# A change to a kernel

A Trainium2 kernel in Tile. Each change is traced through the code before it is run; then its result is given, and at the end why.

## The inputs

From the reference program:

~~~python
D_MODEL = 1024
BATCH = 1
SEQ = 256
DEPTH = 2
N_MEM = 256
HEAD_DIM = 64
MIX_WIDTH = 3 * D_MODEL // 4
MIX_HEADS = MIX_WIDTH // HEAD_DIM
MEM_WIDTH = D_MODEL - MIX_WIDTH
MEM_HEADS = 4
MEM_HEAD_DIM = MEM_WIDTH // MEM_HEADS
DECAY_LORA = 64
AAA_LORA = 64
GATE_LORA = 128
LORA_TOTAL = DECAY_LORA + AAA_LORA + GATE_LORA
RWKV_COLS = 3 * MIX_WIDTH + LORA_TOTAL
CHUNK = 128
GMLP_GROUPS = MIX_HEADS
D_FF = 11 * D_MODEL // 4
N_EXPERTS = 8
TOP_K = 2
N_A = (DEPTH + 1) // 2
N_B = DEPTH // 2
RMS_EPS = 1e-6
GN_EPS = 64e-5
LN_EPS = 1e-5
kernel_name = "hybrid_rwkv7_gmlp_memxattn_moe"
_drawn_inputs = setup_inputs
def setup_inputs(seed: int = 0) -> dict:
    key = jax.random.key(seed)
    ks = iter(jax.random.split(key, 40))
    nrm = lambda shape, scale: jax.random.normal(next(ks), shape, jnp.float32) * scale
    gain = lambda shape: 1.0 + nrm(shape, 0.02)
    d = D_MODEL
    return {
        "x": nrm((BATCH, SEQ, d), 1.0),
        "mem": nrm((BATCH, N_MEM, d), 1.0),
        "mem_norm_g": gain((d,)),
        "norm1_g": gain((DEPTH, d)),
        "w_kv_mem": nrm((DEPTH, d, 2 * MEM_WIDTH), d ** -0.5),
        "w_out": nrm((DEPTH, d, d), d ** -0.5),
        "norm2_g": gain((DEPTH, d)),
        "rwkv_w_in": nrm((N_A, d, RWKV_COLS + MEM_WIDTH), d ** -0.5),
        "rwkv_mu": jax.random.uniform(next(ks), (N_A, RWKV_COLS), jnp.float32, 0.0, 1.0),
        "rwkv_w0": jax.random.uniform(next(ks), (N_A, MIX_WIDTH), jnp.float32, -5.0, -0.5),
        "rwkv_w2": nrm((N_A, DECAY_LORA, MIX_WIDTH), 0.5 * DECAY_LORA ** -0.5),
        "rwkv_a0": nrm((N_A, MIX_WIDTH), 0.1),
        "rwkv_a2": nrm((N_A, AAA_LORA, MIX_WIDTH), AAA_LORA ** -0.5),
        "rwkv_g2": nrm((N_A, GATE_LORA, MIX_WIDTH), GATE_LORA ** -0.5),
        "rwkv_k_k": 0.85 + nrm((N_A, MIX_WIDTH), 0.05),
        "rwkv_k_a": 1.0 + nrm((N_A, MIX_WIDTH), 0.05),
        "rwkv_r_k": nrm((N_A, MIX_HEADS, HEAD_DIM), 0.1),
        "rwkv_lnx_w": gain((N_A, MIX_WIDTH)),
        "rwkv_lnx_b": nrm((N_A, MIX_WIDTH), 0.02),
        "ffn_w_gu": nrm((N_A, d, 2 * D_FF), d ** -0.5),
        "ffn_w_down": nrm((N_A, D_FF, d), D_FF ** -0.5),
        "gmlp_w_in": nrm((N_B, d, 2 * MIX_WIDTH + MEM_WIDTH), d ** -0.5),
        "gmlp_v_ln_g": gain((N_B, MIX_WIDTH)),
        "gmlp_v_ln_b": nrm((N_B, MIX_WIDTH), 0.02),
        "gmlp_w_s": nrm((N_B, GMLP_GROUPS, CHUNK, CHUNK), 0.5 * CHUNK ** -0.5),
        "gmlp_b_s": 1.0 + nrm((N_B, GMLP_GROUPS, CHUNK), 0.02),
        "moe_router": nrm((N_B, d, N_EXPERTS), d ** -0.5),
        "moe_w_gu": nrm((N_B, N_EXPERTS, d, 2 * D_FF), d ** -0.5),
        "moe_w_down": nrm((N_B, N_EXPERTS, D_FF, d), D_FF ** -0.5),
        "final_norm_g": gain((d,)),
    }
def setup_inputs(seed=0):
    import zlib
    import numpy as np
    out = dict(_drawn_inputs(seed))
    spreads = {}
    factors = {'mem_norm_g': 3.955,
     'gmlp_v_ln_g': 78.681,
     'gmlp_v_ln_b': 64.0,
     'final_norm_g': 25.167,
     'rwkv_lnx_w': 9.791,
     'rwkv_lnx_b': 9.857,
     'gmlp_b_s': 24.333,
     'norm2_g': 4.217}
    for name, (base, spread) in spreads.items():
        noise = np.random.default_rng([zlib.crc32(name.encode()), seed]).standard_normal(out[name].shape)
        drawn = base * np.exp(spread * noise) if base else spread * noise
        out[name] = __import__('jax').numpy.asarray(drawn.astype(out[name].dtype))
    for name, factor in factors.items():
        out[name] = (out[name] * factor).astype(out[name].dtype)
    return out
~~~

## The kernel

This version passes the check below. Parts that the changes do not touch are left out, as marked.

~~~python
import math
from contextlib import ExitStack
import concourse.bass as bass
import concourse.tile as tile
from concourse import mybir
from concourse._compat import with_exitstack
F32 = mybir.dt.float32
F32R = mybir.dt.float32r
I32 = mybir.dt.int32
U32 = mybir.dt.uint32
AF = mybir.ActivationFunctionType
ALU = mybir.AluOpType
AX = mybir.AxisListType
PSUM = bass.MemoryType.PSUM
D = 1024
T = 256
KD = D // 128
MIX = 768
NB = MIX // 128
DFF = 2816
KF = DFF // 128
NE = 8
CH = 64
NC = T // CH
NM = NB * NC
# ... lines 26 to 35 left out
        self.ap, self.at, at = ap, {}, 0
# ... lines 37 to 54 left out
def trunk(ctx: ExitStack, tc: tile.TileContext, a: dict, out: bass.AP, dbg=None, full=True):
# ... lines 56 to 59 left out
    ctx.enter_context(tc.manual_schedule(engines={mybir.EngineType.SP}))
    const = ctx.enter_context(tc.tile_pool(name="const", bufs=1))
    small = ctx.enter_context(tc.tile_pool(name="small", bufs=2))
    ps0 = ExitStack()
    md = ctx.enter_context(tc.tile_pool(name="md", bufs=1))
    sqp = ps0.enter_context(tc.tile_pool(name="sqp", bufs=5))
    psA = ps0.enter_context(tc.tile_pool(name="psA", bufs=2, space=PSUM))
    psB = ps0.enter_context(tc.tile_pool(name="psB", bufs=2, space=PSUM))
    psC = ps0.enter_context(tc.tile_pool(name="psC", bufs=3, space=PSUM))
# ... lines 69 to 72 left out
    mm_bank = lambda: bank(psB, "mm")
    acc_bank = lambda: bank(psC, "acc")
    sum_bank = lambda: bank(psD, "sum")
    def mm(o, l, r, start, stop, loose=False):
        pe.matmul(o, l, r, start=start, stop=stop, skip_group_check=loose)
    f256 = lambda name: sqp.tile([128, T], F32, name=name, tag="f256")
    f512 = lambda name: sqp.tile([128, 2, T], F32, name=name, tag="f512", bufs=3)
    flat = lambda t: t.rearrange("p a b -> p (a b)")
    pair = lambda p: p.rearrange("p (a t) -> p a t", a=2)
# ... lines 82 to 95 left out
    class Stream:
# ... lines 97 to 100 left out
        def fetch(self, src):
            n1, n2 = src.shape[1], src.shape[2]
# ... lines 103 to 113 left out
        def fetch_cols(self, w, c0, n):
            if self.early:
                return self.early.pop(0)
            return [self.fetch(v) for v in w.cols(c0, n)]
        def part(self, v):
            n1, n2 = v.shape[1], v.shape[2]
# ... lines 120 to 127 left out
        def blocks(self, w, c0, n):
            vs = self.fetch_cols(w, c0, n)
            kk = vs[0].shape[1]
            width = min(n, max(128, self.size // kk))
            step = self.size // width
            for c in range(0, n, width):
                parts = [self.part(v[:, k:k + step, c:c + width]) for v in vs for k in range(0, kk, step)]
                for j in range(0, width, 128):
                    yield [[part[i][:, k, j:j + 128] for part in parts for k in range(step)] for i in range(2)]
# ... lines 137 to 165 left out
    def lin_cm(o, w, x):
        for k in range(KD):
            mm(o, w[0][k], x[0][k], k == 0, False)
            mm(o, w[1][k], x[0][k], False, False)
            mm(o, w[0][k], x[1][k], False, k == KD - 1)
    def lin_tm(o, w, x, t0, more=False):
        for k in range(KD):
# ... lines 173 to 175 left out
            mm(o, xh, w[1][k], False, k == KD - 1, more)
    def banks_cm(ws_, w, c0, n, x, piece=512, between=False):
        p = None
        pieces = (ws_.blocks(w, c, min(piece, c0 + n - c)) for c in range(c0, c0 + n, piece))
        for j, u in enumerate(u for blocks_ in pieces for u in blocks_):
            if j % 2 == 0:
                p = lin_bank()
            lin_cm(p[:, (j % 2) * T:(j % 2) * T + T], u, x)
            if j % 2 == 1:
                yield p
            elif between:
                yield None
    def ahead(items):
        items = iter(items)
        now = next(items)
        for after in items:
            yield now
            now = after
        yield now
    blocks = lambda t: [t[:, k, :] for k in range(t.shape[1])]
    def split(hi, lo, src, scale=None):
        if scale is None:
            act.activation(hi, src, AF.Copy)
            dve.tensor_tensor(lo, src, hi.bitcast(F32), op=ALU.subtract)
        else:
            act.activation(hi, src, AF.Copy, scale=scale)
            dve.scalar_tensor_tensor(lo, src, scale, hi.bitcast(F32), op0=ALU.mult, op1=ALU.subtract)
    def rstd_of(pool_, ss, n, eps, name):
        r = pool_.tile(list(ss.shape), F32, name=name, tag=name)
        dve.tensor_scalar(r, ss, 1.0 / n, eps, op0=ALU.mult, op1=ALU.add)
# ... lines 206 to 208 left out
    def new_n(pl):
        return (blocks(pl.tile([128, KD, T], F32R, name="nh", tag="nh")),
                blocks(pl.tile([128, KD, T], F32R, name="nl", tag="nl")))
    w0stack = ExitStack()
    raw0 = raw_buffer(w0stack, "raw0", 2048)
    ws = Stream(w0stack, "0", 512, [raw0], 4, "left")
    rl = w0stack.enter_context(tc.tile_pool(name="rl", bufs=1))
    bstack = ExitStack()
    rb = bstack.enter_context(tc.tile_pool(name="rb", bufs=1))
    astack = ExitStack()
    ra = astack.enter_context(tc.tile_pool(name="ra", bufs=1))
    ws.raws.append(lambda: ra.tile([128, NM * 2 * CH], F32, name="rawa", tag="ba"))
    x_tm = md.tile([128, 2, D], F32, name="x_tm", tag="x2")
    x_n = rb.tile([128, 2, D], F32, name="x_n", tag="vT")
    m_tm = md.tile([128, 2, D], F32, name="m_tm", tag="kv")
    scr = rl.tile([128, 2, D], F32, name="scr", tag="BK0")
    for c in range(2):
        sp.dma_start(x_tm[:, c, :], a["x"][0, c * 128:c * 128 + 128, :])
    rows = [("mem_norm_g", a["mem_norm_g"], 8), ("norm1_g", a["norm1_g"], 16),
            ("rwkv_mu", a["rwkv_mu"], 20), ("rwkv_w0", a["rwkv_w0"], 6), ("rwkv_a0", a["rwkv_a0"], 6),
            ("rwkv_k_k", a["rwkv_k_k"], 6), ("rwkv_k_a", a["rwkv_k_a"], 6), ("rwkv_r_k", a["rwkv_r_k"], 6),
            ("rwkv_lnx_w", a["rwkv_lnx_w"], 6), ("rwkv_lnx_b", a["rwkv_lnx_b"], 6), ("norm2_g", a["norm2_g"], 16)]
    ngain, nrows = 24, sum(n for _, _, n in rows)
    early = rl.tile([128, 2048], F32, name="early", tag="rawb")
    w2a2, cmask = early[:, :MIX], early[:, MIX:MIX + T]
    grow, prow = early[:ngain, 1024:1152], early[:nrows - ngain, 1152:1280]
    col = {}
    at = 0
    for i, (name, ap, n) in enumerate(rows):
# ... lines 238 to 243 left out
    wr = const.tile([128, KD, NE], F32, name="wr")
    pool.dma_start(wr, a["moe_router"][0].rearrange("(k p) e -> p k e", p=128))
    g2 = rb.tile([128, MIX], F32, name="g2")
    pool.dma_start(g2, a["rwkv_g2"][0])
    KT, VM = [], []
    pcol = const.tile([128, nrows], F32, name="pcol")
    P = lambda name, b: pcol[:, col[name] + b:col[name] + b + 1]
    omu = const.tile([128, 20], F32, name="omu")
    oka = const.tile([128, 6], F32, name="oka")
    def rms(src, scr, both):
        ss = small.tile([128, 2], F32, name="ss", tag="ss")
        act.activation(scr[:, 0, :], src[:, 0, :], AF.Square, accum_out=ss[:, 0:1])
        if both:
# ... lines 257 to 261 left out
    def turned(src, k, mm_bank):
        p = pair(mm_bank())
# ... lines 264 to 267 left out
    def normed(src, r, scaled, gain, n, mm_bank):
        for c in range(2):
            dve.tensor_scalar(scaled[:, c, :], src[:, c, :], r[:, c:c + 1], None, op0=ALU.mult)
        for k in range(0, KD, 2):
            p = turned(scaled, k, mm_bank)
            for i in range(2):
                if len(n) == 1:
                    act.activation(n[0][k + i], p[:, i, :], AF.Copy, scale=P(gain[0], gain[1] + k + i))
                else:
                    split(n[0][k + i], n[1][k + i], p[:, i, :], P(gain[0], gain[1] + k + i))
    class Norm:
        def __init__(self, gain, n):
            self.gain, self.n = gain, n
        def add(self, k, src):
            split(self.n[0][k], self.n[1][k], src, P(self.gain[0], self.gain[1] + k))
        def squares(self, k, total):
            sq = f512("sqn") if k else total
            act.activation(sq, xT[:, k:k + 2, :], AF.Square)
            if k:
                dve.tensor_tensor(total, total, sq, op=ALU.add)
            if k == KD - 2:
                self.p = mm_bank()
# ... lines 290 to 292 left out
        def scale(self, pl, ss=None):
            r = rstd_of(small, self.p[:, 0:2] if ss is None else ss, D, 1e-6, "rs")
            p = mm_bank()
            for c in range(2):
                pe.transpose(p[:, c * 128:c * 128 + 128], r[:, c:c + 1].to_broadcast([128, 128]), ident)
            rows_ = pl.tile([128, T], F32, name="rows")
            act.activation(rows_, p[:, :T], AF.Copy)
            return r, rows_[:, None, :].to_broadcast([128, 2, T])
    def mem_kv(ws_, i, mh):
        for p in banks_cm(ws_, laid("w_kv_mem", i), 0, 256, mh, 256):
            act.activation(flat(KT[i]), p, AF.Copy)
        yield
        w = ws.cols(laid("w_kv_mem", i), 256, 256)
        p = pair(lin_bank())
        for m in range(2):
            lin_tm(p[:, m, :], w, mh, m * 128)
        act.activation(VM[i], p, AF.Copy)
    def mem_attn(i, qT, hi, lo, bank, sum_bank, tile, pr, together):
        st = small.tile([128, 4, 2, 3], F32, name="st", tag="st")
        prs, po = {}, [None]
        def scores(h):
            half = slice(64 * (h % 2), 64 * (h % 2) + 64)
            prs[h] = pr(h)
            p = pair(bank())
            for c in range(2):
                mm(p[:, c, :], qT[half, h // 2, c * 128:c * 128 + 128], KT[i][half, h // 2, :], True, True)
            dve.tensor_reduce(st[:, h, :, 0], p, axis=AX.X, op=ALU.max)
            dve.tensor_scalar(st[:, h, :, 0], st[:, h, :, 0], -0.125, None, op0=ALU.mult)
            for c in range(2):
                act.activation(prs[h][:, c, :], p[:, c, :], AF.Exp, bias=st[:, h, c, 0:1], scale=0.125,
# ... lines 323 to 328 left out
        def values(h):
# ... lines 330 to 332 left out
            p = pair(bank())
# ... lines 334 to 337 left out
            act.activation(pT, p, AF.Copy)
# ... lines 339 to 342 left out
        for f, h in ([(f, h) for f in (scores, values) for h in range(4)] if together else
                     [(f, h) for h in range(4) for f in (scores, values)]):
            f(h)
            yield
    def some(pieces, n):
        for _ in range(n):
            next(pieces, None)
    preload(AF.Sqrt)
    p = acc_bank()
    for _ in range(14):
        mm(p[:, :128], ones, ones, True, True)
    pg = mm_bank()
    pe.transpose(pg[:, :ngain], grow, ident[:ngain, :ngain])
    dve.tensor_copy(pcol[:, :ngain], pg[:, :ngain])
    n1f = ra.tile([128, KD, T], F32, name="n1f", tag="kr")
    normed(x_tm, rms(x_tm, scr, True), x_n, ("norm1_g", 0), [blocks(n1f)], mm_bank)
    bones = const.tile([128, 128], F32, name="bones")
    pool.memset(bones, 0.0)
    pool.memset(bones[0:64, 0:64], 1.0)
    pool.memset(bones[64:128, 64:128], 1.0)
    cent = rl.tile([128, 128], F32, name="cent")
    dve.scalar_tensor_tensor(cent, bones, -1.0 / 64, ident, op0=ALU.mult, op1=ALU.add)
    gmask = rl.tile([128, 128], F32, name="gmask")
    for s in range(2):
        h = slice(64 * s, 64 * s + 64)
        dve.tensor_scalar(gmask[h, 0:64], jp[h, 64 * s:64 * s + 64], 0.0, None, op0=ALU.is_gt)
        dve.tensor_scalar(gmask[h, 64:128], jp[h, 64 * s:64 * s + 64], 0.0, None, op0=ALU.is_ge)
    pool.memset(cmask, 1.0)
    pool.memset(cmask[:, 0:T:CH], 0.0)
    pg = mm_bank()
    pe.transpose(pg[:, :nrows - ngain], prow, ident[:nrows - ngain, :nrows - ngain])
    dve.tensor_copy(pcol[:, ngain:], pg[:, :nrows - ngain])
    dve.tensor_scalar(omu, pcol[:, col["rwkv_mu"]:col["rwkv_mu"] + 20], -1.0, 1.0, op0=ALU.mult, op1=ALU.add)
    dve.tensor_scalar(oka, pcol[:, col["rwkv_k_a"]:col["rwkv_k_a"] + 6], -1.0, 1.0, op0=ALU.mult, op1=ALU.add)
    dve.tensor_tensor(wr, wr, pcol[:, col["norm2_g"] + KD:col["norm2_g"] + 2 * KD, None].to_broadcast([128, KD, NE]),
                      op=ALU.mult)
    w_in = laid("rwkv_w_in", 0)
    def lerp(dst, ps, j):
        act.activation(dst, ps, AF.Copy, scale=omu[:, j:j + 1])
        dve.scalar_tensor_tensor(dst[:, 1:], ps[:, :T - 1], P("rwkv_mu", j), dst[:, 1:], op0=ALU.mult, op1=ALU.add)
    n1 = []
    def split_n1():
        n1.extend(md.tile([128, KD, T], F32R, name=n, tag=n) for n in ("nh", "nl"))
        for k in range(0, KD, 2):
# ... lines 387 to 411 stand in the diff
                if done:
                    done(p)
                yield p
            return products()
        return begin
    def mem_keys(i):
        def begin():
            us = list(ws.blocks(laid("w_kv_mem", i), 0, 256))
            def products():
                p = lin_bank()
                for j in range(2):
                    lin_cm(p[:, j * T:j * T + T], us[j], mh)
                    if j == 0:
                        yield None
                act.activation(flat(KT[i]), p, AF.Copy)
                yield p
            return products()
        return begin
    def mem_values(i):
        def begin():
            w = ws.cols(laid("w_kv_mem", i), 256, 256)
            def products():
                p = pair(lin_bank())
                for m in range(2):
                    lin_tm(p[:, m, :], w, mh, m * 128)
                    if m == 0:
                        yield None
                act.activation(VM[i], p, AF.Copy)
                yield p
# ... lines 441 to 443 left out
    def mem_rows():
        def begin():
            def turns():
                mh.extend(new_n(md))
                for c in range(2):
                    dve.tensor_scalar(m_tm[:, c, :], m_tm[:, c, :], rm[:, c:c + 1], None, op0=ALU.mult)
                for k in range(0, KD, 2):
                    p = turned(m_tm, k, lin_bank)
                    for i in range(2):
                        split(mh[0][k + i], mh[1][k + i], p[:, i, :], P("mem_norm_g", k + i))
                    if k == KD - 2:
                        kv = md.tile([128, 8, T], F32, name="kv", tag="kv")
                        for i in range(2):
                            KT.append(kv[:, 4 * i:4 * i + 2, :])
                            VM.append(kv[:, 4 * i + 2:4 * i + 4, :])
                    yield None
            return turns()
        return begin
    rawb = lambda: rl.tile([128, 2048], F32, name="rawb", tag="rawb")
    def values_of(i):
        def done(p):
            for j in range(2):
# ... lines 466 to 474 stand in the diff
    lora = rb.tile([128, 2, T], F32, name="lora")
    p = whole_bank()
    for c in range(2):
        sp.dma_start(m_tm[:, c, :], a["mem"][0, c * 128:c * 128 + 128, :])
    for j in range(2):
        lerp(lora[:, j, :], p[:, j * T:(j + 1) * T], 18 + j)
    act.activation(lora[0:64, 0, :], lora[0:64, 0, :], AF.Tanh)
    act.activation(lora[:, 1, :], lora[:, 1, :], AF.Sigmoid)
    pack = ra.tile([128, 4, NB, T], F32, name="pack", tag="pack")
    cum, PD, av, am = [pack[:, i] for i in range(4)]
    for b in range(0, NB, 2):
        p, pa = mm_bank(), acc_bank()
        for j in range(2):
            c = slice((b + j) * 128, (b + j) * 128 + 128)
            mm(p[:, j * T:j * T + T], w2a2[0:64, c], lora[0:64, 0, :], True, True)
            mm(pa[:, j * T:j * T + T], w2a2[64:128, c], lora[64:128, 0, :], True, True)
        for j in range(2):
            sg = f256("sg")
            act.activation(sg, p[:, j * T:j * T + T], AF.Sigmoid, bias=P("rwkv_w0", b + j))
            act.activation(av[:, b + j, :], pa[:, j * T:j * T + T], AF.Sigmoid, bias=P("rwkv_a0", b + j))
            dve.tensor_tensor_scan(cum[:, b + j, :], cmask, sg, 0.0, op0=ALU.mult, op1=ALU.add)
            dve.tensor_scalar(am[:, b + j, :], av[:, b + j, :], P("rwkv_k_a", b + j), oka[:, b + j:b + j + 1],
                              op0=ALU.mult, op1=ALU.add)
    act.activation(PD, cum, AF.Exp, scale=-EM)
    PC = rb.tile([128, NB, NC], F32, name="PC")
    pool.tensor_copy(PC, PD.rearrange("p b (c j) -> p b c j", c=NC)[:, :, :, CH - 1])
    act.activation(cum, cum, AF.Exp, scale=EM)
    dve.tensor_tensor(am, am, cum, op=ALU.mult)
    dve.tensor_tensor(av, av, cum, op=ALU.mult)
    AR = rb.tile([128, NB, NC, 2, CH], F32, name="AR")
    BKs = [rl.tile([128, n, NC, 3, CH], F32, name="BK", tag=f"BK{i}") for i, n in enumerate((4, 2))]
    BK = [t[:, b] for t in BKs for b in range(t.shape[1])]
    bv = rb.tile([128, NB, T], F32, name="bv")
    c4 = lambda t, b: t[:, b, :].rearrange("p (c j) -> p c j", c=NC)
    sel2 = bones[:, 0:128:64]
    def per_head(o, r, n):
        ex = f512("ex")
        act.activation(flat(ex)[:, :128 * n].rearrange("p (h d) -> p h d", d=64),
                       r[:, :, None].to_broadcast([128, 2 * n, 64]), AF.Copy)
        for j in range(n):
            pe.transpose(o[:, j, :], flat(ex)[:, 128 * j:128 * j + 128], ident)
    kstack = ExitStack()
    kp = kstack.enter_context(tc.tile_pool(name="kp", bufs=2))
    for i in range(3):
        p = whole_bank()
        pn = acc_bank()
        nk = small.tile([128, 2, 2, 2], F32, name="nk", tag="nk")
        kT = kp.tile([128, 2, T], F32, name="kT", tag="kT")
        for j in range(2):
            b = 2 * i + j
            lerp(kT[:, j, :], p[:, j * T:(j + 1) * T], 6 + b)
            sq = f256("sqk")
            act.activation(sq, kT[:, j, :], AF.Square, scale=P("rwkv_k_k", b))
            for c in range(2):
                mm(pn[:, 4 * j + 2 * c:4 * j + 2 * c + 2], sq[:, c * 128:c * 128 + 128], sel2, True, True)
        nk_ = nk.rearrange("p a b c -> p (a b c)")
        dve.tensor_scalar(nk_, pn[:, :8], 1e-24, None, op0=ALU.max)
        act.activation(nk_, nk_, AF.Sqrt)
        dve.reciprocal(nk_, nk_)
        p = mm_bank()
        per_head(p.rearrange("p (n t) -> p n t", n=4), nk_, 4)
        for j in range(2):
            b = 2 * i + j
            kk = f256("kk")
            dve.scalar_tensor_tensor(kk, kT[:, j, :], P("rwkv_k_k", b), p[:, j * T:j * T + T],
                                     op0=ALU.mult, op1=ALU.mult)
            kk = kk.rearrange("p (c j) -> p c j", c=NC)
            dve.scalar_tensor_tensor(AR[:, b, :, 0, 1:], kk[:, :, 1:], -1.0, c4(PD, b)[:, :, :CH - 1],
                                     op0=ALU.mult, op1=ALU.mult)
            act.activation(AR[:, b, :, 0, 0], kk[:, :, 0], AF.Copy, scale=-1.0)
            dve.tensor_tensor(BK[b][:, :, 0, :], kk, c4(av, b), op=ALU.mult)
# ... lines 546 to 553 stand in the diff
    rat = astack.enter_context(tc.tile_pool(name="rat", bufs=1))
    TT = rat.tile([128, NM, CH], F32, name="TT")
    W = rat.tile([128, NB, NC, CH], F32, name="W")
    sstack = ExitStack()
    rs_ = sstack.enter_context(tc.tile_pool(name="rs", bufs=1))
    banks2 = lambda: [acc_bank().rearrange("p (m c) -> p m c", c=32) for _ in range(2)]
    ND = rs_.tile([128, 32, 32], F32, name="ND", tag="ND")
    GM = flat(W.rearrange("p b c j -> p (b c) j"))[:, :NM * 32].rearrange("p (m i) -> p m i", i=32)
    top16 = rs_.tile([128, 1], F32, name="top16")
    pool.memset(ND[:, NM:], 0.0)
    pool.memset(GM[:, :, 0:16], 0.0)
    pool.memset(top16, 0.0)
    for r in range(0, 128, 32):
        pool.memset(top16[r:r + 16], 1.0)
    NL = rs_.tile([128, 32, 32], F32, name="NL", tag="NL")
    TL = TT.rearrange("p m i -> p (m i)")[:, :1024].rearrange("p (i j) -> p i j", i=32)
    prod = rs_.tile([128, 512], F32, name="prod", tag="prod")
    pool.memset(TL, 0.0)
    pool.memset(flat(TL)[:, 0:1024:33], 1.0)
    pn = banks2()
    for b in range(NB):
        for c in range(NC):
            m = b * NC + c
            for s, q, r in quads:
                h, k = halves[s], slice(32 * q, 32 * q + 32)
                mm(pn[m // 16][r, m % 16, :], BK[b][h, c, 0, k], AR[h, b, c, 0, k], True, True)
    for p, (m0, m1) in zip(pn, runs):
        act.activation(ND[:, m0:m1], p[:, :m1 - m0], AF.Copy)
        act.activation(GM[:, m0:m1, 16:32], p[:, :m1 - m0, 16:32], AF.Copy, scale=top16)
    dve.transpose(NL, ND.rearrange("p m i -> p i m"))
    def sub(t, off, dims):
        base = t[:, 0, 0:1]
        return bass.AP(tensor=base.tensor, offset=base.offset + off, ap=[list(base.ap[0])] + dims)
    for i in range(1, 16):
        pr = prod[:, :2 * i * i].rearrange("p (q c j) -> p q c j", q=2, c=i)
        dve.tensor_tensor(pr, sub(TL, 0, [[528, 2], [1, i], [32, i]]), sub(NL, 32 * i, [[528, 2], [0, i], [1, i]]),
                          op=ALU.mult)
        dve.tensor_reduce(sub(TL, 32 * i, [[528, 2], [1, i]]), pr, axis=AX.X, op=ALU.add)
    T32 = rs_.tile([128, 32, 32], F32, name="T32", tag="NL")
    T32t = rs_.tile([128, 32, 32], F32, name="T32t", tag="ND")
    dve.transpose(T32.rearrange("p m j -> p j m"), TL.rearrange("p i j -> p j i"))
    dve.transpose(T32t.rearrange("p m i -> p i m"), TL)
# ... lines 596 to 629 stand in the diff
            for s in range(2):
# ... lines 631 to 652 stand in the diff
        for s in range(2):
            h = halves[s]
            p = mm_bank().rearrange("p (m d) -> p m d", d=CH)
            for i in range(2):
                for c in range(NC):
                    pe.transpose(p[:, i * NC + c, :], flat(BK[b + i][h, c, s:s + 2, :]), ident[h, h])
            act.activation(BKt[:, s, b * NC:(b + 2) * NC, :], p, AF.Copy)
    for j in (32, 0):
        act.activation(TT[:, :, j:j + 32], T32t[:, :NM], AF.Copy)
    for s in range(2):
        pool.memset(TT[64 * s + 32:64 * s + 64, :, 0:32], 0.0)
    pz = banks2()
    for m in range(NM):
        for s in range(2):
            lo_, hi_ = slice(64 * s, 64 * s + 32), slice(64 * s + 32, 64 * s + 64)
            mm(pz[m // 16][hi_, m % 16, :], G[lo_, s, m, 32:64], T32[lo_, m, :], True, True)
    Z2 = rs_.tile([128, NM, 32], F32, name="Z2", tag="Z")
    for p, (m0, m1) in zip(pz, runs):
        act.activation(Z2[32:64, m0:m1], p[32:64, :m1 - m0], AF.Copy)
        dve.tensor_copy(Z2[96:128, m0:m1], p[96:128, :m1 - m0])
    for c in range(1, NC):
        p = mm_bank().rearrange("p (b v) -> p b v", v=CH)
        for b in range(NB):
            for h in halves:
                mm(p[h, b, :], AR[h, b, c, 0, :], ident[h, h], True, True)
        act.activation(AR[:, :, c, 0, :], p[:, :NB, :], AF.Copy)
    pz = banks2()
    for m in range(NM):
        for s in range(2):
            lo_, hi_ = slice(64 * s, 64 * s + 32), slice(64 * s + 32, 64 * s + 64)
            mm(pz[m // 16][lo_, m % 16, :], Z2[hi_, m, :], TT[hi_, m, 32:64], True, True)
    for p, (m0, m1) in zip(pz, runs):
        act.activation(TT[0:32, m0:m1, 32:64], p[0:32, :m1 - m0], AF.Copy)
        dve.tensor_copy(TT[64:96, m0:m1, 32:64], p[64:96, :m1 - m0])
    dbg("TT", TT.rearrange("p a b -> p (a b)"))
    some(flow, 1)
    VU = ra.tile([128, 2, NM, CH], F32, name="VU", tag="kr")
    slot = lambda s, c: (c + 1) % NC if s else c
    for b in range(NB):
        p = mm_bank().rearrange("p (w d) -> p w d", w=4)
        for w in range(4):
            f = (w + 3) % 4
# ... lines 695 to 700 stand in the diff
        for b in range(NB):
            for s in range(2):
# ... lines 703 to 708 stand in the diff
    dve.tensor_tensor(eye2, ident[:, 0:64], ident[:, 64:128], op=ALU.add)
# ... lines 710 to 717 stand in the diff
                mm(p[h, b, :], TT[h, b * NC + c, :], AR[h, b, c, 0, :], True, True)
            for b, s, h in heads:
                mm(pt[h, b, :], AR[h, b, c, 0, :], TT[h, b * NC + c, :], True, True)
            dve.tensor_copy(Q[:, c::NC, :], p[:, :NB, :])
            act.activation(QT[:, c::NC, :], pt[:, :NB, :], AF.Copy)
        p = state(acc_bank)
        for b, s, h in heads:
            mm(p[h, b, :], TT[h, b * NC + c, :], W[h, b, c, :], True, True)
        act.activation(VU[0:64, 0, slot(0, c)::NC, :], p[0:64, :NB, :], AF.Copy)
        dve.tensor_copy(VU[64:128, 1, slot(1, c)::NC, :], p[64:128, :NB, :])
        if 0 < c < NC - 1:
            p = state(mm_bank)
# ... lines 730 to 747 stand in the diff
    mx = [blocks(mg[:, i]) + blocks(mo[i]) for i in range(2)]
    def ys(c):
        p = mm_bank().rearrange("p (b v) -> p b v", v=CH)
        pairs = [(b, s) for b in range(NB) for s in range(2)]
        for b, s in pairs:
            mm(p[halves[s], b, :], VU[:, s, b * NC + slot(s, c), :], G[:, s, b * NC + c, 64:128], b == 0,
               c == 0 and b == NB - 1, True)
        for b, s in pairs if c else ():
            h = halves[s]
            mm(p[h, b, :], S[(c - 1) % 3][h, b, :], AR[h, b, c, 1, :], False, b == NB - 1, True)
        act.activation(yT[:, :, c * CH:(c + 1) * CH], p[:, :NB, :], AF.Copy)
        act.activation(W[:, :, c], p[:, :NB, :], AF.Square)
    def group_norm(c0):
        t = slice(c0 * CH, c0 * CH + 128)
        p = sum_bank()
        for b in range(NB):
            mm(p[:, 2 * b:2 * b + 2], W[:, b, c0:c0 + 2, :].rearrange("p c v -> p (c v)"), sel2, True, True)
        rg = rstd_of(small, p[:, :2 * NB], 64, 64e-5, "rg")
        yield
        for b in range(0, NB, 3):
            p = mm_bank().rearrange("p (b t) -> p b t", b=4)
# ... lines 769 to 771 left out
            dve.tensor_tensor(y, y, gl[:, b:b + 3, t], op=ALU.mult)
            dve.tensor_tensor(y, y, bv[:, b:b + 3, t], op=ALU.add)
            split(mg[:, 0, b:b + 3, t], mg[:, 1, b:b + 3, t], y)
    def state_of(c):
        p = state(acc_bank)
        for b, s, h in heads:
            mm(p[h, b, :], BKt[:, s, b * NC + c, :], VU[:, s, b * NC + slot(s, c), :], b == 0, c == 0 and b == NB - 1, True)
        for b, s, h in heads if c else ():
            mm(p[h, b, :], AR[h, b, c, 0, :], S[c - 1][h, b, :], False, b == NB - 1, True)
        dve.tensor_tensor(S[c], p[:, :NB, :], PC[:, :, c, None].to_broadcast([128, NB, CH]), op=ALU.mult)
    def add_state(c):
        p = state(acc_bank)
        for b, s, h in heads:
            mm(p[h, b, :], QT[h, b * NC + c, :], S[c - 1][h, b, :], True, True)
        for s in range(2):
            u = VU[halves[s], s, slot(s, c)::NC, :]
            dve.tensor_tensor(u, p[halves[s], :NB, :], u, op=ALU.add)
    pr = ra.tile([128, 6, 2, T], F32, name="pr", tag="ba")
    attn = mem_attn(0, qT, blocks(mo[0]), blocks(mo[1]), acc_bank, sum_bank, lambda h: pr[:, 4 + h % 2], lambda h: pr[:, h], True)
# ... lines 791 to 804 stand in the diff
    ssx = small.tile([128, 2, 4], F32, name="ssx")
    def mixed():
        for c0 in range(0, D, 256):
            w = ws.cols(laid("w_out", 0), c0, 256)
            p = pair(lin_bank())
            for c in range(2):
                lin_tm(p[:, c, :], w, mx, c * 128)
            x = x_tm[:, :, c0:c0 + 256]
            dve.tensor_tensor(x, p, x, op=ALU.add)
            for c in range(2):
                act.activation(f256("sqx"), x[:, c, :], AF.Square, accum_out=ssx[:, c, c0 // 256:c0 // 256 + 1])
            yield c0 // 128
    early = [ws.fetch_cols(laid("w_out", 0), c0, 256) for c0 in (0, 256)]
    astack.close()
    bstack.close()
    raws1 = [raw_buffer(ctx, f"raw1{i}", 2048, "right") for i in range(6)][::-1]
    ws.raws = raws1
    early += [ws.fetch_cols(laid("w_out", 0), c0, 256) for c0 in (512, 768)]
    ws.early = early
    ws1 = Stream(ctx, "1", 1024, raws1, 4, "right")
    xp = ctx.enter_context(tc.tile_pool(name="xp", bufs=1, side="right"))
    xT = xp.tile([128, KD, T], F32, name="xT", tag="xT")
    n2 = new_n(md)
    nrm = Norm(("norm2_g", 0), n2)
    for k in ahead(mixed()):
        p = turned(x_tm, k, mm_bank)
        act.activation(xT[:, k:k + 2, :], p, AF.Copy)
        for i in range(2):
            nrm.add(k + i, p[:, i, :])
    ss = small.tile([128, 2], F32, name="ss", tag="ss")
    dve.tensor_reduce(ss, ssx, axis=AX.X, op=ALU.add)
    dbg("x_mix0", xT.rearrange("p a b -> p (a b)"))
    w0stack.close()
    ws = ws1
    fstack = ExitStack()
    fp = fstack.enter_context(tc.tile_pool(name="ffn", bufs=1))
    _, rn = nrm.scale(fp, ss)
    hh = fp.tile([128, KF, T], F32R, name="hh")
    hl = fp.tile([128, KF, T], F32R, name="hl")
    for i in range(0, KF, 4):
        n = min(4, KF - i)
        sil = [f512("sil") for _ in range(n // 2)]
        for part in range(2):
            for j, p in enumerate(banks_cm(ws, laid("ffn_w_gu", 0), part * DFF + 128 * i, 128 * n, n2)):
                if part == 0:
                    dve.tensor_tensor(sil[j], pair(p), rn, op=ALU.mult)
                    act.activation(sil[j], sil[j], AF.Silu)
                else:
                    up = f512("up")
                    dve.tensor_tensor(up, pair(p), rn, op=ALU.mult)
# ... lines 855 to 857 left out
    pd = [pair(acc_bank()) for _ in range(3)] + [pair(sum_bank())]
    n1 = new_n(md)
    nrm = Norm(("norm1_g", 8), n1)
    for i, n in [(i, min(4, KF - i)) for i in range(0, KF, 4)]:
        end = i + n == KF
        wd = [(i + j, w) for j, w in enumerate(ws.rows(laid("ffn_w_down", 0), i, n))]
        for o, k, (lh, ll) in ([(o, k, w) for o in range(KD) for k, w in wd] if end else
                               [(o, k, w) for k, w in wd for o in range(KD)]):
# ... lines 866 to 870 left out
            if k == KF - 1 and o % 2:
                dve.tensor_tensor(xT[:, o - 1:o + 1, :], pd[o // 2], xT[:, o - 1:o + 1, :], op=ALU.add)
                for j in (o - 1, o):
                    nrm.add(j, xT[:, j, :])
    total = fp.tile([128, 2, T], F32, name="total")
    for o in range(0, KD, 2):
# ... lines 877 to 879 left out
    ws.raws += [raw_buffer(ctx, f"raw2{i}", 2048, "right") for i in range(4)]
    mr = ctx.enter_context(tc.tile_pool(name="mr", bufs=1, side="right"))
    before = mr.tile([128, 128], F32, name="before")
    dve.tensor_scalar(before, jp, 0.0, None, op0=ALU.is_gt)
# ... lines 884 to 887 left out
    gstack = ExitStack()
    gp = gstack.enter_context(tc.tile_pool(name="gm", bufs=1))
    lng = gp.tile([128, MIX], F32, name="lng")
    lnb = gp.tile([128, MIX], F32, name="lnb")
    wsr = gp.tile([128, 12, 128], F32, name="wsr", tag="mgh")
    vg = gp.tile([128, 2, MIX], F32, name="vg", tag="vg")
# ... lines 894 to 900 left out
    pool.dma_start(lng, bc(a["gmlp_v_ln_g"], MIX))
    pool.dma_start(lnb, bc(a["gmlp_v_ln_b"], MIX))
# ... lines 903 to 906 left out
    rc_, rn = nrm.scale(gp)
    w_in = laid("gmlp_w_in", 0)
    qT = gp.tile([128, 2, T], F32, name="qT1")
    for p in banks_cm(ws, w_in, 2 * MIX, 256, n1):
        dve.tensor_tensor(qT, pair(p), rn, op=ALU.mult)
    mo = [[], []]
    pr = md.tile([128, 4, 2, T], F32, name="pr", tag="x2")
    attn = mem_attn(1, qT, mo[0], mo[1], mm_bank, sum_bank, lambda h: f512("pT"), lambda h: pr[:, h], True)
    some(attn, 4)
    for f, n in ((0, 512), (512, 256)):
        w = ws.cols(w_in, MIX + f, n)
        for c in range(2):
            p = lin_bank()
            lin_tm(p[:, :n], w, n1, c * 128)
            act.activation(vg[:, c, f:f + n], p[:, :n], AF.Gelu, scale=rc_[:, c:c + 1])
    for g in range(0, 12, 4):
        p = mm_bank().rearrange("p (g t) -> p g t", g=4)
        for i in range(4):
            pe.transpose(p[:, i, :], wsr[:, g + i, :], ident)
        dve.tensor_tensor(wsT[:, g:g + 4, :], p, upto[:, None, :].to_broadcast([128, 4, 128]), op=ALU.mult)
# ... lines 927 to 933 left out
    for c in range(2):
        dve.tensor_scalar(vg[:, c, :], vg[:, c, :], mv[:, c, 0:1], rv[:, c:c + 1], op0=ALU.subtract, op1=ALU.mult)
        dve.tensor_tensor(vg[:, c, :], vg[:, c, :], lng, op=ALU.mult)
        dve.tensor_tensor(vg[:, c, :], vg[:, c, :], lnb, op=ALU.add)
    mg = [gp.tile([128, NB, T], F32R, name="mgh", tag="mgh"), mgl]
    for i, (n, g) in enumerate((("oh1", "lng"), ("ol1", "lnb"))):
        mo[i] += blocks(gp.tile([128, 2, T], F32R, name=n, tag=g))
    mx = [blocks(mg[i]) + mo[i] for i in range(2)]
    def spatial(b, u):
        p = acc_bank().rearrange("p (b c t) -> p b c t", b=2, c=2)
# ... lines 944 to 949 left out
        for i in range(2):
            dve.tensor_tensor(t[:, i, :].rearrange("p (c t) -> p c t", c=2), p[:, i, :, :],
                              bs[:, b + i, None, :].to_broadcast([128, 2, 128]), op=ALU.add)
# ... lines 953 to 955 left out
    for f, n in ((0, 512), (512, 256)):
        for p in banks_cm(ws, w_in, f, n, n1):
            u = f512("u")
            dve.tensor_tensor(u, pair(p), rn, op=ALU.mult)
            act.activation(u, u, AF.Gelu)
            some(attn, 2)
# ... lines 962 to 969 left out
    B3 = lambda t: t[:, :, None].to_broadcast([128, 2, NE])
# ... lines 971 to 976 left out
    def slots(e0, base):
        dm = mr.tile([128, 2, 2, 128], F32R, name="dm", tag="dm")
        at = pos[:, :, e0:e0 + 2]
        if base:
            at = me.tile([128, 2, 2], F32, name="at", tag="at", bufs=1)
            dve.tensor_scalar(at, pos[:, :, e0:e0 + 2], -float(base), None, op0=ALU.add)
# ... lines 983 to 987 left out
    def routes(then):
# ... lines 989 to 995 left out
        dve.tensor_tensor(sel, oh[0], oh[1], op=ALU.add)
        pl = acc_bank()
# ... lines 998 to 1008 left out
    def gates():
        ss = small.tile([128, 2], F32, name="ssm", tag="ss")
        dve.tensor_reduce(ss, ssq, axis=AX.X, op=ALU.add)
# ... lines 1012 to 1014 left out
        for c in range(2):
            act.activation(vv[:, c, 0:1], vv[:, c, 0:1], AF.Exp, scale=r[:, c:c + 1])
        dve.tensor_scalar(vv[:, :, 1], vv[:, :, 0], 1.0, None, op0=ALU.add)
# ... lines 1018 to 1046 left out
    held = None
# ... lines 1048 to 1082 left out
    psM = ctx.enter_context(tc.tile_pool(name="psM", bufs=2, space=PSUM))
    psG = ctx.enter_context(tc.tile_pool(name="psG", bufs=4, space=PSUM))
    gu_bank = lambda: bank(psG, "gu")
    mm_bank = lambda: bank(psM, "mm")
    y_bank = lambda: bank(psY, "py")
    me = ctx.enter_context(tc.tile_pool(name="me", bufs=2))
    mo = ctx.enter_context(tc.tile_pool(name="mo", bufs=1))
# ... lines 1090 to 1117 left out
    def gate_up(x, rs, hh, hl, step, at):
        for f in range(0, DFF, 512):
            n = min(512, DFF - f)
            ps = [gu_bank()[:, :n] for _ in range(2)]
# ... lines 1122 to 1133 left out
    def down(hh, hl, gw, step, at, last):
        py = [y_bank() for _ in range(2)]
# ... lines 1136 to 1149 left out
        yt = mo.tile([128, 2, 2, 512], F32R, name="ys", tag="ys")
        ys = [[yt[:, o, i] for i in range(2)] for o in range(2)]
# ... lines 1152 to 1195 left out
    def experts(base, feed):
        ahead_ = []
        def at(i, f, front=False):
# ... lines 1199 to 1211 left out
        for e in range(NE):
# ... lines 1213 to 1224 left out
            ys = down(hh, hl, gw[:, 0:1], step, at, last if e == NE - 1 else None)
# ... lines 1226 to 1265 left out
~~~

## The check

Each version is built for the chip and then run in the instruction-level simulator with its race detector on. The run must end, and the outputs must be finite and agree with the reference within bounds. A version can fail by a data race, a semaphore race, a deadlock, NaN or inf, wrong values, a read of memory that it has not written, or a refusal by the build. The simulator fills memory that was never written with NaN and refuses most reads of bytes that still belong to an earlier tile. Tile gives a tile its slot at its first write; tiles of one tag take their slots in the order in which the code first writes them, while other ready work may be reordered; a deadlock over slots is found when the kernel is built.

## Change 1, to the kernel above

~~~diff
--- before.py
+++ after.py
@@ -387,25 +387,18 @@
             act.activation(n1[0][:, k:k + 2], n1f[:, k:k + 2], AF.Copy)
             dve.tensor_tensor(n1[1][:, k:k + 2], n1f[:, k:k + 2], n1[0][:, k:k + 2].bitcast(F32), op=ALU.subtract)
         n1[:] = [blocks(t) for t in n1]
-    def project(c0, whole, done=None):
+    def project(c0, done=None):
         def begin():
             if c0 == MIX + 256:
                 ws.raws.append(rawb)
-            elif c0 == 2 * MIX:
+            elif c0 == 2560:
                 ws.raws = [raw0, rawb]
-            if not whole:
-                if not n1:
-                    split_n1()
-                us = list(ws.blocks(w_in, c0, 256))
-            else:
-                v = ws.fetch_cols(w_in, c0, 256)[0]
+            v = ws.fetch_cols(w_in, c0, 256)[0]
             def products():
                 p = lin_bank()
                 for j in range(2):
                     o = p[:, j * T:j * T + T]
-                    if not whole:
-                        lin_cm(o, us[j], n1)
-                    for k in range(KD if whole else 0):
+                    for k in range(KD):
                         mm(o, v[:, k, j * 128:j * 128 + 128], n1f[:, k, :], k == 0, k == KD - 1)
                     if j == 0:
                         yield None
@@ -466,9 +459,9 @@
                 lerp(vT[:, 2 * i + j, :T], p[:, j * T:(j + 1) * T], 12 + 2 * i + j)
             act.activation(vT[:, 2 * i:2 * i + 2, T:], vT[:, 2 * i:2 * i + 2, 0:CH], AF.Copy)
         return done
-    todo = [project(2304, True)] + [project(MIX + 256 * i, i < 2) for i in range(3)] + [project(256 * i, False) for i in range(3)]
-    todo += [project(2 * MIX + 256 * i, False, values_of(i)) for i in range(3)]
-    todo += [project(2560, False, lambda p: act.activation(flat(qT), p, AF.Copy)), mem_rows()]
+    todo = [project(2304)] + [project(MIX + 256 * i) for i in range(3)] + [project(256 * i) for i in range(3)]
+    todo += [project(2560, lambda p: act.activation(flat(qT), p, AF.Copy))]
+    todo += [project(2 * MIX + 256 * i, values_of(i)) for i in range(3)] + [mem_rows()]
     todo += [f(i) for i in range(2) for f in (mem_keys, mem_values)]
     flow = (p for units in ahead(begin() for begin in todo) for p in units)
     whole_bank = lambda: next(p for p in flow if p is not None)
@@ -546,8 +539,6 @@
             dve.tensor_tensor(BK[b][:, :, 1, :], c4(kT, j), c4(am, b), op=ALU.mult)
             act.activation(BK[b][:, :, 2, :], BK[b][:, :, 0, :], AF.Copy)
     kstack.close()
-    order = ExitStack()
-    order.enter_context(tc.manual_schedule(engines={mybir.EngineType.PE}))
     halves = [slice(0, 64), slice(64, 128)]
     quads = [(s, q, slice(64 * s + 32 * q, 64 * s + 32 * q + 32)) for s in range(2) for q in range(2)]
     runs = ((0, 16), (16, NM))
@@ -596,34 +587,25 @@
     rm = rms(m_tm, bv.rearrange("p b t -> p (b t)")[:, None, :D].to_broadcast([128, 2, D]), False)
     vT = rb.tile([128, NB, T + CH], F32, name="vT")
     qT = rb.tile([128, 2, T], F32, name="qT")
-    def bonus(i, ts):
-        def f():
-            pb = mm_bank()
-            for j in range(2):
-                mm(pb[:, j * T:j * T + T], bones, ts[j], True, True)
-            act.activation(bv[:, 2 * i:2 * i + 2, :], pair(pb), AF.Copy)
-        return f
-    later = []
     for i in range(3):
         p = whole_bank()
-        ts = []
+        pb = mm_bank()
         for j in range(2):
             b = 2 * i + j
             rT = f256("rT")
             lerp(rT, p[:, j * T:(j + 1) * T], b)
             dve.tensor_tensor(AR[:, b, :, 1, :], rT.rearrange("p (c j) -> p c j", c=NC), c4(PD, b), op=ALU.mult)
-            ts.append(f256("bt"))
-            dve.scalar_tensor_tensor(ts[j].rearrange("p (c j) -> p c j", c=NC), AR[:, b, :, 1, :], P("rwkv_r_k", b),
+            t = f256("bt")
+            dve.scalar_tensor_tensor(t.rearrange("p (c j) -> p c j", c=NC), AR[:, b, :, 1, :], P("rwkv_r_k", b),
                                      BK[b][:, :, 1, :], op0=ALU.mult, op1=ALU.mult)
-        for f in later:
-            f()
-        later = [bonus(i, ts)]
+            mm(pb[:, j * T:j * T + T], bones, t, True, True)
+        act.activation(bv[:, 2 * i:2 * i + 2, :], pair(pb), AF.Copy)
+    order = ExitStack()
+    order.enter_context(tc.manual_schedule(engines={mybir.EngineType.PE}))
     G = ra.tile([128, 2, NM, 128], F32, name="G", tag="pack")
     for b in range(NB):
-        if b == 1:
-            later[0]()
-        if b % 2 == 0:
-            some(flow, 1)
+        if b % 2:
+            some(flow, (2, 2, 1)[b // 2])
         bank_ = mm_bank if b % 2 else acc_bank
         ps = [bank_().rearrange("p (c i) -> p c i", c=NC) for _ in range(2)]
         for c in range(NC):
@@ -631,22 +613,22 @@
                 h = halves[s]
                 mm(ps[s][:, c, :], flat(BK[b][h, c, s:s + 2, :]), flat(AR[h, b, c, :, :]), True, True)
         for s in range(2):
-            dve.tensor_tensor(G[:, s, b * NC:(b + 1) * NC, :], ps[s],
-                              gmask[:, None, :].to_broadcast([128, NC, 128]), op=ALU.mult)
-    def within(left, right):
-        p = banks2()
+            act.activation(G[:, s, b * NC:(b + 1) * NC, :], ps[s], AF.Copy)
+    def within(left, right, bank_):
+        p = [bank_().rearrange("p (m c) -> p m c", c=32) for _ in range(2)]
         for m in range(NM):
             for s, q, r in quads:
                 mm(p[m // 16][r, m % 16, :], left[r, m, :], right[r, m, :], True, True)
         return [(p[i][:, :m1 - m0], slice(m0, m1)) for i, (m0, m1) in enumerate(runs)]
     Z = rs_.tile([128, NM, 32], F32, name="Z", tag="Z")
-    (p0, w0), (p1, w1) = within(GM, T32)
+    (p0, w0), (p1, w1) = within(GM, T32, mm_bank)
     act.activation(Z[:, w0], p0, AF.Copy)
     dve.tensor_copy(Z[:, w1], p1)
     some(flow, 1)
-    for t, lr in ((T32, (T32t, Z)), (T32t, (Z, T32t))):
-        for p, w in within(*lr):
-            dve.tensor_tensor(t[:, w], p, t[:, w], op=ALU.add)
+    both = within(T32t, Z, acc_bank) + within(Z, T32t, mm_bank)
+    for i, (p, w) in enumerate(both):
+        t = T32t if i > 1 else T32
+        dve.tensor_tensor(t[:, w], p, t[:, w], op=ALU.add)
     some(flow, 1)
     BKt = ra.tile([128, 2, NM, CH], F32, name="BKt", tag="ba")
     for b in range(0, NB, 2):
@@ -695,6 +677,10 @@
             mm(p[:, w, :], vT[:, b, f * CH:f * CH + 128], cent, True, True)
         act.activation(VU[0:64, 1, b * NC:(b + 1) * NC, :], p[0:64, :, 64:128], AF.Copy)
         act.activation(VU[64:128, 0, b * NC:(b + 1) * NC, :], p[64:128, :, 0:64], AF.Copy)
+    for b in range(NB):
+        for s in range(2):
+            g = G[:, s, b * NC:(b + 1) * NC, :]
+            dve.tensor_tensor(g, g, gmask[:, None, :].to_broadcast([128, NC, 128]), op=ALU.mult)
     sstack.close()
     for c in range(NC):
         p = mm_bank().rearrange("p (b v) -> p b v", v=CH)
@@ -703,6 +689,18 @@
                 h, o = halves[s], halves[1 - s]
                 mm(p[h, b, :], G[o, s, b * NC + c, 0:64], VU[o, s, b * NC + slot(s, c), :], True, True)
         act.activation(W[:, :, c], p[:, :NB, :], AF.Copy)
+    gl = rl.tile([128, NB, T], F32, name="gl", tag="BK1")
+    def gate():
+        for b in range(0, NB, 2):
+            dve.tensor_tensor(bv[:, b:b + 2, :], bv[:, b:b + 2, :], vT[:, b:b + 2, :T], op=ALU.mult)
+            p = mm_bank()
+            for j in range(2):
+                mm(p[:, j * T:j * T + T], g2[:, (b + j) * 128:(b + j) * 128 + 128], lora[:, 1, :], True, True)
+            for j in range(2):
+                act.activation(gl[:, b + j, :], p[:, j * T:j * T + T], AF.Copy, scale=P("rwkv_lnx_w", b + j))
+                dve.scalar_tensor_tensor(bv[:, b + j, :], bv[:, b + j, :], P("rwkv_lnx_b", b + j), p[:, j * T:j * T + T],
+                                         op0=ALU.add, op1=ALU.mult)
+            yield
     rat2 = astack.enter_context(tc.tile_pool(name="rat2", bufs=1))
     S = [rat2.tile([128, NB, CH], F32, name=f"S{i}") for i in range(3)]
     eye2 = rat2.tile([128, CH], F32, name="eye2")
@@ -710,8 +708,10 @@
     heads = [(b, s, halves[s]) for b in range(NB) for s in range(2)]
     Q, QT = [G[:, i, :, 0:64] for i in range(2)]
     state = lambda bank: bank().rearrange("p (b v) -> p b v", v=CH)
+    gates = gate()
     for c in range(NC):
-        some(flow, 1)
+        some(flow, (2, 2, 2, 1)[c])
+        some(gates, c // 2)
         if c:
             p, pt = state(mm_bank), state(mm_bank)
             for b, s, h in heads:
@@ -730,18 +730,6 @@
             for b, s, h in heads:
                 mm(p[h, b, :], Q[h, b * NC + c, :], BKt[h, s, b * NC + c, :], True, True)
             dve.tensor_tensor(AR[:, :, c, 0, :], p[:, :NB, :], eye2[:, None, :].to_broadcast([128, NB, CH]), op=ALU.add)
-    gl = rl.tile([128, NB, T], F32, name="gl", tag="BK1")
-    def gate():
-        for b in range(0, NB, 2):
-            dve.tensor_tensor(bv[:, b:b + 2, :], bv[:, b:b + 2, :], vT[:, b:b + 2, :T], op=ALU.mult)
-            p = mm_bank()
-            for j in range(2):
-                mm(p[:, j * T:j * T + T], g2[:, (b + j) * 128:(b + j) * 128 + 128], lora[:, 1, :], True, True)
-            for j in range(2):
-                act.activation(gl[:, b + j, :], p[:, j * T:j * T + T], AF.Copy, scale=P("rwkv_lnx_w", b + j))
-                dve.scalar_tensor_tensor(bv[:, b + j, :], bv[:, b + j, :], P("rwkv_lnx_b", b + j), p[:, j * T:j * T + T],
-                                         op0=ALU.add, op1=ALU.mult)
-            yield
     yT = rb.tile([128, NB, T], F32, name="yT", tag="vT")
     mg = rl.tile([128, 2, NB, T], F32R, name="mg", tag="BK0")
     mo = [rl.tile([128, 2, T], F32R, name=n) for n in ("oh", "ol")]
@@ -791,14 +779,11 @@
     fill = lambda: some(flow, 1)
     other = lambda: some(attn, 1)
     norms = [group_norm(c0) for c0 in (0, 2)]
-    norm = lambda i: lambda: some(norms[i], 1)
-    gates = gate()
-    steps_ = [lambda: state_of(0), fill, lambda: state_of(1), lambda: add_state(1), fill, lambda: state_of(2), lambda: add_state(2),
-              fill, lambda: ys(0), fill, lambda: add_state(3), lambda: ys(1), lambda: some(gates, 3), norm(0), fill, lambda: ys(2), fill, norm(0),
-              lambda: ys(3), other, other, norm(1), other, other, fill, norm(1)]
-    steps_ += [fill, fill, fill, other, other, other, other]
-    for f in steps_:
-        f()
+    for f in (lambda: state_of(0), fill, lambda: state_of(1), lambda: add_state(1), gates, lambda: state_of(2), lambda: add_state(2),
+              fill, lambda: add_state(3), lambda: ys(0), lambda: ys(1), other, lambda: ys(2), other, norms[0], fill, lambda: ys(3),
+              other, other, norms[0], norms[1], fill, other, fill, norms[1], other, other, fill, other, fill):
+        f() if callable(f) else some(f, 1)
+    some(attn, 99)
     some(flow, 99)
     order.close()
     ws.raws.append(lambda: md.tile([128, 2048], F32, name="rawc", tag="nl"))
~~~

### Trace

1. The hunks in order.
 - `project`: loses `whole` and the split path. Every unit now reads `v` (a raw buffer) and `n1f` (`ra`, tag "kr"). The raw reset moves to `c0 == 2560`.
 - `todo`: the query unit 2560 comes before the three value units, and `mem_rows` follows them.
 - `order`, the manual PE order, opens after the r loop.
 - r loop: the bonus product is issued at once into an mm bank. `later` is gone.
 - G loop: flow counts move to odd b, and G is copied unmasked by ACT.
 - `within` takes a bank function, and the two T32 updates share four banks.
 - A masking loop over G is added on DVE after VU.
 - `gl` and `gate` move up, and gates run inside the c loop.
 - The c loop takes flow (2, 2, 2, 1). The tail list is reordered.

2. Flow count. Seven `whole_bank()` calls take unit 2304, three k units and three r units. Each unit yields None, then p, and `whole_bank` skips the None. Still to come: the query unit (2 items), values 0, 1 and 2 (6), `mem_rows` (4), two keys and two values (8).
 The G loop takes 2 at b=1, 2 at b=3 and 1 at b=5, making 5. One after Z makes 6, one after the T32 updates 7, and the `some(flow, 1)` before VU 8. That is exactly the query unit and three value units.
 Is vT complete when VU reads `vT[:, b, f * CH:f * CH + 128]`? `done(p)` runs before `yield p`, so the eighth item includes the last vT lerp and its wrap copy. Closed with no spare item.

3. Does longer use of `n1f` collide with VU, which takes tag "kr"? The last n1f read is in item 8, ahead of VU's first write in the code. The slot passes from one to the other without a cycle. The tag must hold 2·24·64 = 3072 floats for VU anyway, so nothing grows.

4. Raw buffers. `v` is now read by matmuls directly, so a buffer lives until its matmuls end. `ahead` calls unit u+1's `begin` before unit u's products, so two are live at once.
 `ws.raws.append(rawb)` happens in the begin of MIX+256, which runs while the k loop fetches its first bank. That is after `w2a2` and `cmask` have been read from `early`, the other "rawb" tile.
 The reset `ws.raws = [raw0, rawb]` is at todo position 7 in both versions. The rotation inside `fetch` is left out. If the new load meets unit 6's buffer, the SP load waits for matmuls whose own data was loaded earlier on SP. No wait points backwards.
 The "ba" buffer is last used by an r unit, and all r products precede BKt's first write.

5. Operands of the new products: F32 weights by F32 `n1f`, 8 k-steps of 128, N=256, `k == 0` starting and `k == KD - 1` stopping. Each half of a lin bank finishes before the other starts, so the second start costs no sums. Each raw view is 8·256 = 2048 floats, raw0's full size. Plain fp32 replaces a three-product split, so accuracy should not fall.

6. `split_n1` is never called now. Who reads list `n1`? Only the removed branch did; later `n1 = new_n(md)` rebinds it. "nh" and "nl" are first taken by `mem_rows`, before n2. Closed.

7. Bonus: `pb` gets two completed products, halves 0–255 and 256–511, then is copied to bv. Each turn takes four f256 tiles out of five. `t` is written before its product and bv is written after `rm` used it as scratch. PE is not in manual order here, but the pb slots are handed over in code order.

8. G unmasked. Does anything read it before the mask loop? Yes: `mm(pz[m // 16][hi_, m % 16, :], G[lo_, s, m, 32:64], T32[lo_, m, :], True, True)`. Rows 64s to 64s+31 are local times 0–31, and columns 32–63 are later times. The mask there is `jp[h, 64 * s:64 * s + 64] > 0`, on `jp`, whose definition is left out. Either it is 1 throughout this block, or it was 0 throughout and the passing kernel's lower-left inverse block would vanish. With jp as column minus row, as `before` and the causal use imply, it is 1: the smallest difference is 32−31 = 1. So masked and unmasked agree exactly in that block.
 Could an unmasked entry be inf and give NaN times 0? A chunk sums 64 sigmoids, each below 1; with EM near 0.61 (its definition is left out) the exponent stays below about 39, or e^39 ≈ 1e17. Two such factors with normal data stay far below the fp32 limit.

9. The other G readers, `G[o, s, b * NC + c, 0:64]` for W, Q and QT's overwrites and `ys`, all follow the mask loop. It visits 6·2 slices of 4 chunks, 48 = 2·24. Its operands are both SBUF starting at partition 0. G takes "pack" after the r loop's last PD read: 2·24·128 = 6144 = 4·6·256 floats.

10. `within`. Two acc banks hold T32t·Z and two mm banks hold Z·T32t. `i > 1` picks T32t for the mm pair, matching the old pairs. Neither product reads T32. The T32t writes wait for both sets of reads. mm has 2 slots and the earlier pair is emptied into Z before; acc has 3. Each quad writes its own 32 partitions.

11. Gates. `some(gates, c // 2)` gives 0, 0, 1, 1, and the tail's `gates` entry gives the third: b=0, 2, 4 all done. gl takes "BK1" (1536 floats, the same as 2·4·3·64), and its first write at c=2 follows the BKt transposes, BK's last readers. bv, vT, g2 and lora are ready.
 Slots: the gate's mm bank is emptied by ACT and DVE operations that need nothing later on PE, so `p, pt` can follow. All vT readers now precede yT's first write in `ys(0)`, which takes "vT".

12. The c loop takes 7 items: four `mem_rows`, keys 0 whole, and the first half of values 0. The first `fill` in the tail completes VM[0]. The first `other` (scores) comes later. KT was appended at k == 6. Seven fills against 5 remaining items is harmless, since `next(pieces, None)` is used.

13. Tail. `callable` is false for a generator, so `some(f, 1)` runs it. `state_of` 0, 1, add 1, `state_of` 2, add 2, add 3 keep their relative order; `ys(c)` comes after each VU update it needs. norms[0] starts after ys(0) and ys(1); norms[1] after ys(3). Each is advanced twice, as before.
 `other` occurs 8 times: four scores, four values. pr takes "ba" first at a score, after `state_of(2)`'s BKt read.
 Does a sum bank held across values meet norms[1]? Its `sum_bank()` call is in its first half, ahead of the fifth `other`, so no. The left-out lines of `values` do not alter that order.

14. Weighing. No suspicion was followed to a failure. The riskiest new access is the unmasked read of G in step 8, closed by `G[lo_, s, m, 32:64]` lying wholly where the mask is 1. Next is the exact flow count of 8 before VU, which closes by arithmetic. Remaining doubt lies in the unseen stream rotation and in slot scheduling under manual PE order. The forecast is that the version passes.

Verdict before the run: it passes the check (chance of passing: 82 in 100).

### Result

The version passed the check. It also gave the right result on a Trainium2 chip.

## Why change 1 passed

A near version deadlocked:

~~~text
DeadlockException: Deadlock detected!
Tile VU_1412 (needed by I-1418, InstActivation from kernel.py::678) is waiting for a slot of tag 'kr' of pool 'ra' (bufs=1); all of that tag's slots are held by n1f_152.
Tile mm_1427 (needed by I-1428, InstMatmult from kernel.py::77) is waiting for a slot of tag 'mm' (without tag= or offset=, a tile's tag is its name) of pool 'psB' (bufs=2); all of that tag's slots are held by mm_1413, mm_1420.
Tile rawb_1747 (needed by I-1748, InstDMACopy from kernel.py::107) is waiting for a slot of tag 'rawb' (without tag= or offset=, a tile's tag is its name) of pool 'rl' (bufs=1); all of that tag's slots are held by rawb_1172.
[cut]
~~~

From that version to this one:

~~~diff
--- before.py
+++ after.py
@@ -392,5 +392,5 @@
             if c0 == MIX + 256:
                 ws.raws.append(rawb)
-            elif c0 == 2 * MIX:
+            elif c0 == 2560:
                 ws.raws = [raw0, rawb]
             v = ws.fetch_cols(w_in, c0, 256)[0]
@@ -461,6 +461,6 @@
         return done
     todo = [project(2304)] + [project(MIX + 256 * i) for i in range(3)] + [project(256 * i) for i in range(3)]
-    todo += [project(2 * MIX + 256 * i, values_of(i)) for i in range(3)]
-    todo += [project(2560, lambda p: act.activation(flat(qT), p, AF.Copy)), mem_rows()]
+    todo += [project(2560, lambda p: act.activation(flat(qT), p, AF.Copy))]
+    todo += [project(2 * MIX + 256 * i, values_of(i)) for i in range(3)] + [mem_rows()]
     todo += [f(i) for i in range(2) for f in (mem_keys, mem_values)]
     flow = (p for units in ahead(begin() for begin in todo) for p in units)
@@ -606,5 +606,5 @@
     for b in range(NB):
         if b % 2:
-            some(flow, 1)
+            some(flow, (2, 2, 1)[b // 2])
         bank_ = mm_bank if b % 2 else acc_bank
         ps = [bank_().rearrange("p (c i) -> p c i", c=NC) for _ in range(2)]
~~~

The tightest place is the "kr" slot of pool `ra`: `n1f` holds it and `VU` takes it next. Because every projection now reads `n1f` directly, all of those products must come before VU's first write. PE stands in written order there.

`some(flow, (2, 2, 1)[b // 2])` gives 5 items, and the three single calls before VU bring that to 8. With the query unit moved ahead of the values, 8 is exactly the query's 2 items plus the values' 6, so no `n1f` read remains.

The near version took 3 + 3 = 6 items. Those covered the three value units and left query unit 2560 for after VU. Its message says VU_1412, needed by an activation, waits for "kr", held by n1f_152. Both mm slots are held too, likely by banks that VU's copies should empty, so PE likely stops before the query products that would release `n1f`. The rawb_1747 load is likely stuck behind the same cycle.

The message shows only that `n1f` still held its slot. A tile's release depends on all its accessors in Tile, and the reader order comes from the code. Before the change, the query used the split `n1` in `md`, so it did not hold `n1f`.

The trace in hindsight. The forecast was right. Step 2's count of 8 with step 3's "the last n1f read is in item 8, ahead of VU's first write" decided it, and the near run shows that very cycle when the count falls short. Step 4's buffer rotation rested on left-out lines of `fetch`, and step 8 on unseen `jp` and a guessed EM near 0.61; the pass settles both for this build and these inputs. Step 14 ranked the unmasked G read above the flow count, though the near version broke at the count.

To carry over. When interleaved units start reading a tile whose slot a later tile takes, count the items pulled before that tile's first write and check that every reader, not only the producers of the next operand, is among them. Under a manual engine order, one unit left over can close a slot cycle.
